# A change to a kernel

A Trainium2 kernel in Tile for eight cores. Each change is traced through the code before it is run; then its result is given, and at the end why.

## The inputs

From the reference program:

~~~python
D_MODEL = 1024
BATCH = 1
SEQ = 1024
DEPTH = 1
CHUNK = 64
Q_BLOCK = 128
SGU_CHUNK = 128
HEAD_DIM = 64
D_ATTN = D_MODEL // 2
N_ATTN_HEADS = D_ATTN // HEAD_DIM
D_SGU = D_MODEL // 2
SGU_GROUP_DIM = 64
N_SGU_GROUPS = D_SGU // SGU_GROUP_DIM
D_MIX = D_ATTN + D_SGU
D_IN = 3 * D_ATTN + N_ATTN_HEADS + 2 * D_SGU
D_FF = -(-8 * D_MODEL // (3 * 256)) * 256
EPS = 1e-6
D_MIX_2 = D_MODEL
SC_WIDTH = D_MIX_2 // 4
SC_GROUPS = 4
SC_KERNEL = 3
GDN_WIDTH = D_MIX_2 // 2
GDN_HEADS = 4
GDN_HEAD_DIM = GDN_WIDTH // GDN_HEADS
GDN_CONV = 4
GDN_CHUNK = 64
SB_WIDTH = D_MIX_2 - SC_WIDTH - GDN_WIDTH
SB_HEADS = 4
SB_HEAD_DIM = SB_WIDTH // SB_HEADS
SB_BLOCK = 128
D_FF_2 = 256 * ((8 * D_MODEL // 3 + 255) // 256)
FFN_CONV = 3
NORM_EPS = 1e-6
SPLIT_SIZES = (SC_WIDTH, SC_WIDTH, SC_WIDTH,
               GDN_WIDTH, GDN_WIDTH, GDN_WIDTH, GDN_WIDTH, GDN_HEADS, GDN_HEADS,
               SB_WIDTH, SB_WIDTH, SB_WIDTH)
_drawn_inputs = setup_float32
def setup_float32(seed=0):
    out = dict(first_inputs(seed))
    for name, value in second_inputs(seed + 1).items():
        if name != "x":
            out[name + "_2"] = value
    return out
def setup_float32(seed=0):
    import zlib
    import numpy as np
    out = dict(_drawn_inputs(seed))
    spreads = {}
    factors = {'sgu_ln_g': 3.972,
     'sgu_ln_b': 8.0,
     'w_gdn_norm_2': 8.0,
     'w_norm_ffn_2': 4.312,
     'w_norm_final_2': 2.784}
    for name, (base, spread) in spreads.items():
        noise = np.random.default_rng([zlib.crc32(name.encode()), seed]).standard_normal(out[name].shape)
        drawn = base * np.exp(spread * noise) if base else spread * noise
        out[name] = __import__('jax').numpy.asarray(drawn.astype(out[name].dtype))
    for name, factor in factors.items():
        out[name] = (out[name] * factor).astype(out[name].dtype)
    return out
def setup_inputs():
    return {k: jnp.asarray(v).astype(jnp.bfloat16) for k, v in setup_float32(0).items()}
~~~

## The kernel

This version passes the check below. Parts that the changes do not touch are left out, as marked.

~~~python
import numpy as np
import ml_dtypes
from concourse import mybir
import concourse.bass as bass
AF = mybir.ActivationFunctionType
ALU = mybir.AluOpType
AX = mybir.AxisListType
BF = mybir.dt.bfloat16
F32 = mybir.dt.float32
G = [list(range(8))]
NEG = -1.0e30
EPS = 1e-6
FF = 352
FT = [(0, 128), (128, 128), (256, 96)]
# ... lines 15 to 18 left out
def _consts():
    i = np.arange(128)
    r, c = i[:, None], i[None, :]
    ident = (r == c).astype(np.float32)
    ones = np.ones((128, 128), np.float32)
    cmask = np.where(c > r, NEG, 0.0)
    cmaskT = np.where(r > c, NEG, 0.0)
    negtri = np.where(r >= c, -1.0, 0.0)
    cb = [ident, ones, cmask, cmaskT, negtri, -ones]
    q = np.arange(64)
    p64 = (i % 64)[:, None]
    f64 = q[None, :]
    maskA = np.where(p64 <= f64, 0.0, NEG)
    maskU = np.where(p64 < f64, 0.0, NEG)
    id64 = (p64 == f64).astype(np.float32)
    cb += [np.concatenate([maskA, maskU], 1), np.concatenate([id64, id64], 1)]
    def um(m):
        return ((p64 // (2 * m) == f64 // (2 * m)) & (f64 % (2 * m) >= m) & (p64 % (2 * m) < m)).astype(np.float32)
    cb += [np.concatenate([um(1), um(2)], 1), np.concatenate([um(4), um(8)], 1), np.concatenate([um(16), um(32)], 1)]
    cb = np.concatenate(cb, 1).astype(ml_dtypes.bfloat16)
    tri = (r <= c).astype(np.float32)
    same = (r // 64 == c // 64)
    trig = ((r <= c) & same).astype(np.float32)
# ... lines 42 to 48 stand in the diff
    for core in range(8):
        p = core % 2
        for par in range(2):
            f = p if par == 0 else 1 - p
            sm[core, :, 2 * par] = np.maximum(strict, f)
            sm[core, :, 2 * par + 1] = f * strict
            fl[core, :, par] = f
            fl[core, :, 2 + par] = 1 - f
            fl[core, :, 4 + par] = 0.125 * f
            fl[core, :, 6 + par] = 0.125 * (1 - f)
    return cb, cf, sm.astype(ml_dtypes.bfloat16), fl
def bc(ap, shape):
    return ap.to_broadcast(shape)
def kernel(tc, ins, outs):
    nc = tc.nc
    V, S, T, GP, SY = nc.vector, nc.scalar, nc.tensor, nc.gpsimd, nc.sync
    out = outs[0]
    dbg_list = DBG
    def dbg(name, ap):
        if dbg_list is None:
            return
        d = nc.dram_tensor("dbg_" + name, list(ap.shape), ap.dtype)
        SY.dma_start(out=d[:], in_=ap)
        dbg_list.append("dbg_" + name)
    cb_np, cf_np, sm_np, fl_np = _consts()
    cb_d = nc.inline_tensor(cb_np, name="c_cb")
# ... lines 75 to 77 left out
    pid = SY.partition_id()
    pidv = V.partition_id()
    pidg = GP.partition_id()
    x = ins["x"][0]
    w_in = ins["w_in"][0].rearrange("(k p) n -> p k n", p=128)
    w_out = ins["w_out"][0].rearrange("(k p) n -> p k n", p=128)
    w_gu = ins["w_gate_up"][0].rearrange("(k p) n -> p k n", p=128)
    w_dn = ins["w_down"][0]
    w_mi = ins["w_mix_in_2"][0].rearrange("(k p) n -> p k n", p=128)
    w_mo = ins["w_mix_out_2"][0].rearrange("(k p) n -> p k n", p=128)
    w_up2 = ins["w_ffn_up_2"][0].rearrange("(k p) n -> p k n", p=128)
    w_dn2 = ins["w_ffn_down_2"][0]
    from contextlib import ExitStack
    es = ExitStack()
    with es:
        cp = es.enter_context(tc.sbuf_pool(name="cp", bufs=1))
        wp = es.enter_context(tc.sbuf_pool(name="wp", bufs=1))
        ap_ = es.enter_context(tc.sbuf_pool(name="act", bufs=1))
        rot = es.enter_context(tc.sbuf_pool(name="rot", bufs=2))
        ps = es.enter_context(tc.psum_pool(name="ps", bufs=1))
        def pt(shape, dt=F32, tag="A"):
            return ps.tile(shape, dt, name="ps" + tag, tag=tag, bufs=5 if tag == "A" else 3)
# ... lines 100 to 106 stand in the diff
        cmaskT = cb[:, 384:512]
        negtri = cb[:, 512:640]
        negones = cb[:, 640:768]
# ... lines 110 to 126 stand in the diff
        onesf = cf[:, 128:256]
        trig = cf[:, 256:384]
# ... lines 129 to 173 stand in the diff
        SY.dma_start(out=wo[:], in_=w_out)
        wgu = wp.tile([128, 8, 2 * FF], BF, name="wgu", tag="W11")
        SY.dma_start(out=wgu[:, :, 0:FF], in_=w_gu[:, :, bass.ds(pid * FF, FF)])
        SY.dma_start(out=wgu[:, :, FF:2 * FF], in_=w_gu[:, :, bass.ds(pid * FF + 2816, FF)])
# ... lines 178 to 183 stand in the diff
        alog = bcast("alog", ins["gdn_a_log_2"][0], 4)
        dtb = bcast("dtb", ins["gdn_dt_bias_2"][0], 4)
        smk = cp.tile([128, 4, 128], BF, name="smk")
# ... lines 187 to 194 stand in the diff
            SY.dma_start(out=wm[:, :, dst:dst + n], in_=w_mi[:, :, bass.ds(off, n)])
        ldm(0, hs * 128 + 768, 128)
        ldm(128, hs * 128 + 1280, 128)
        ldm(256, pid * 64 + 1792, 64)
        ldm(320, hs * 64 + 3336, 64)
        ldm(384, hs * 64 + 2824, 64)
        ldm(448, hs * 64 + 3080, 64)
        V.memset(wm[:, :, 512:544], 0.0)
        wab = cp.tile([128, 8, 8], BF, name="wab")
        SY.dma_start(out=wab[:], in_=w_mi[:, :, 2816:2824])
        ldm(544, pid * 32, 32)
        ldm(576, pid * 32 + 256, 32)
        ldm(608, pid * 32 + 512, 32)
        wgz = wp.tile([128, 8, 512], BF, name="wgz", tag="W16b")
        SY.dma_start(out=wgz[:], in_=w_mi[:, :, 2304:2816])
        wo2 = wp.tile([128, 8, 1024], BF, name="wo2", tag="W16a")
        SY.dma_start(out=wo2[:], in_=w_mo)
        wgu2 = wp.tile([128, 8, 2 * FF], BF, name="wgu2", tag="W16b")
        SY.dma_start(out=wgu2[:, :, 0:FF], in_=w_up2[:, :, bass.ds(pid * FF, FF)])
        SY.dma_start(out=wgu2[:, :, FF:2 * FF], in_=w_up2[:, :, bass.ds(pid * FF + 2816, FF)])
        wd2 = wp.tile([128, 3, 1024], BF, name="wd2", tag="W6")
        for i, (o, n) in enumerate(FT):
            SY.dma_start(out=wd2[0:n, i, :], in_=w_dn2[o:o + n, :])
        def rstd_small(ss, n, D, name):
            v = rot.tile([128, n], F32, name="rsv" + name)
            V.tensor_scalar(out=v[:], in0=ss, scalar1=1.0 / D, scalar2=EPS, op0=ALU.mult, op1=ALU.add)
            r = rot.tile([128, n], F32, name="rsr" + name)
            GP.tensor_tensor(out=r[:], in0=v[:], in1=nhalf[:, 0:n], op=ALU.pow)
            return r
# ... lines 224 to 227 left out
        junk = cp.tile([128, 1024], BF, name="junk")
        def norm_T(xf, gcol, name):
            s = sumsq(xf, name, junk[:])
            r = rstd_small(s[:], 1, 1024, name)
            xn = rot.tile([128, 1024], BF, name="xn")
            V.tensor_scalar(out=xn[:], in0=xf, scalar1=r[:], scalar2=None, op0=ALU.mult)
            return transp(xn, gcol, name)
        def transp(xn, gcol, name):
            o = rot.tile([128, 8, 128], BF, name="xnT", bufs=1)
            for i in range(4):
                pp = pt([128, 2, 128], BF)
                for k in range(2):
                    T.transpose(pp[:, k, :], xn[:, (2 * i + k) * 128:(2 * i + k + 1) * 128], ident)
                if gcol is None:
                    V.tensor_copy(o[:, 2 * i:2 * i + 2, :], pp[:])
                else:
                    V.tensor_tensor(out=o[:, 2 * i:2 * i + 2, :], in0=pp[:], in1=bc(gcol[:, 2 * i:2 * i + 2].unsqueeze(2), [128, 2, 128]), op=ALU.mult)
            return o
        def norm_ag(xf, gcol, name):
            s = sumsq(xf, name, junk[:])
            r = rstd_small(s[:], 1, 1024, name)
            xn = rot.tile([128, 1024], BF, name="xn", bufs=1)
            V.tensor_scalar(out=xn[:], in0=xf, scalar1=r[:], scalar2=None, op0=ALU.mult)
            own, got = [], []
            for i in range(4):
                own.append(rot.tile([128, 2, 128], BF, name="xnp%d" % i))
                got.append(ap_.tile([128, 8, 2, 128], BF, name="xg%s%d" % (name, i), tag="xg%d" % i))
            fl = "p r k t -> p r (k t)"
            with tc.collective(replica_groups=G, shared_outs=[g[:].rearrange(fl) for g in got], sems=4) as cc:
                ns = []
                for i in range(4):
                    pp = pt([128, 2, 128], BF)
                    for k in range(2):
                        T.transpose(pp[:, k, :], xn[:, (2 * i + k) * 128:(2 * i + k + 1) * 128], ident)
                    V.tensor_tensor(out=own[i][:], in0=pp[:], in1=bc(gcol[:, 2 * i:2 * i + 2].unsqueeze(2), [128, 2, 128]), op=ALU.mult)
                    ns.append(cc.remote_dma_broadcast_einops(got[i][:].rearrange(fl), own[i][:].rearrange("p k t -> p (k t)"), remote_sem=cc.sems[i], repeat="R p f -> S p R f"))
                for i in range(4):
                    cc.wait_inc(cc.sems[i], ns[i], acquire=[got[i][:].rearrange(fl)])
            return own, got
        def gmm(p, w, c0, n, got, h, ks):
            for k in ks:
                T.matmul(p[0:n, :], lhsT=w[:, k, c0:c0 + n], rhs=got[k // 2][:, 4 * h:4 * h + 4, k % 2, :], start=(k == 0), stop=(k == 7))
        def a2a(dst, src):
            with tc.collective(replica_groups=G, shared_outs=[dst], sems=1) as cc:
# ... lines 272 to 347 stand in the diff
                w = min(512, n - b0)
                pq = pt([128, 512])
                last = b0 + w == n
                T.matmul(pq[:, 0:w], lhsT=qT[:, t * 128:(t + 1) * 128], rhs=kT[:, b0:b0 + w], start=True, stop=not last)
                if last:
                    T.matmul(pq[:, w - 128:w], lhsT=ident, rhs=cmask, start=False, stop=True)
                parts.append((pq, b0, w))
            for i, (pq, b0, w) in enumerate(parts):
# ... lines 356 to 426 stand in the diff
                p = pt([128, 512])
                for k in range(8):
# ... lines 429 to 436 stand in the diff
            ys = [bF.tile([128, 8, 256], BF, name="ys%d" % c) for c in range(4)]
            yr = [ap_.tile([128, 8, 256], BF, name="yr%d" % c, tag="yr%d" % c) for c in range(4)]
            with tc.collective(replica_groups=G, shared_outs=[y[:] for y in yr], sems=4) as cc:
                ns = []
                for c in range(4):
                    for t2 in range(4):
                        p = pt([128, 2, 256])
                        for t in range(2):
                            for i, (o, n) in enumerate(FT):
                                T.matmul(p[:, t, :], lhsT=hT[0:n, i, (2 * t2 + t) * 128:(2 * t2 + t + 1) * 128], rhs=wd[0:n, i, c * 256:(c + 1) * 256], start=(i == 0), stop=(i == 2))
                        if t2 % 2:
                            S.activation(out=ys[c][:, 2 * t2:2 * t2 + 2, :], in_=p[:], func=AF.Copy)
                        else:
                            V.tensor_copy(ys[c][:, 2 * t2:2 * t2 + 2, :], p[:])
                    ns.append(cc.remote_dma_broadcast_einops(yr[c][:], ys[c][:], remote_sem=cc.sems[c], rearrange="R p S f -> S p R f"))
                for c in range(4):
                    cc.wait_inc(cc.sems[c], ns[c], acquire=[yr[c][:]])
            for c in range(4):
                p = pt([128, 256], tag="B")
                for r in range(8):
                    T.matmul(p[:], lhsT=ident, rhs=yr[c][:, r, :], start=(r == 0), stop=(r == 7))
                V.tensor_tensor(out=x2[:, c * 256:(c + 1) * 256], in0=p[:], in1=res[:, c * 256:(c + 1) * 256], op=ALU.add)
            return x2
        def gate_up(w, got, evac):
            order = [(i, gu) for i in range(3) for gu in range(2)]
# ... lines 462 to 467 left out
            for i in range(3):
                pp = [pt([128, 512]) for _ in range(2)]
# ... lines 470 to 473 left out
        bF = pool.enter_context(tc.sbuf_pool(name="bF1", bufs=1, reuse_waits="tile"))
        _, got = norm_ag(x1[:], g_ffn, "f1")
# ... lines 476 to 486 left out
        V.scalar_tensor_tensor(out=x3[:], in0=x2[:], scalar=r[:], in1=fg[:], op0=ALU.mult, op1=ALU.mult)
# ... lines 488 to 490 left out
        b2 = pool.enter_context(tc.sbuf_pool(name="b2", bufs=1, reuse_waits="tile"))
        r2 = pool.enter_context(tc.sbuf_pool(name="r2", bufs=2, reuse_waits="tile"))
        PEE, ACTE = mybir.EngineType.PE, mybir.EngineType.Activation
        own, got = norm_ag(x3[:], g_mix2, "m2")
        es2 = ExitStack()
        es2.enter_context(tc.manual_schedule(engines={ACTE, PEE}))
        def drain(g):
            for _ in g:
                pass
# ... lines 500 to 506 left out
        pz = pt([128, 512], tag="B")
# ... lines 508 to 517 left out
        S.activation(out=nea[:], in_=alog[:], func=AF.Exp)
        V.tensor_tensor(out=ab[:, 0:4], in0=pab[:, 0:4], in1=dtb[:], op=ALU.add)
        V.tensor_scalar(out=ab[:, 4:8], in0=pab[:, 4:8], scalar1=-1.0, scalar2=None, op0=ALU.mult)
        V.scalar_tensor_tensor(out=nab[:], in0=ab[:], scalar=-1.0, in1=ab[:], op0=ALU.mult, op1=ALU.min)
        S.activation(out=nab[:], in_=nab[:], func=AF.Exp)
        S.activation(out=nab[:], in_=nab[:], func=AF.Ln, bias=1.0)
        V.scalar_tensor_tensor(out=ab[:], in0=ab[:], scalar=0.0, in1=nab[:], op0=ALU.max, op1=ALU.add)
        gg = b2.tile([128, 4], F32, name="gg")
        V.scalar_tensor_tensor(out=gg[:], in0=ab[:, 0:4], scalar=-1.0, in1=nea[:], op0=ALU.mult, op1=ALU.mult)
# ... lines 527 to 535 left out
        V.tensor_tensor(out=rv[:, :, 1], in0=gc, in1=ab[:, 4:8], op=ALU.subtract)
        dx = b2.tile([128, 4, 2, 64], F32, name="dx", tag="f2")
        V.tensor_tensor(out=dx[:], in0=bc(id64f.unsqueeze(1).unsqueeze(1), [128, 4, 2, 64]), in1=bc(rv[:].unsqueeze(3), [128, 4, 2, 64]), op=ALU.mult)
        acc_step(1)
        pE = pt([128, 4, 2, 64], tag="B")
        T.matmul(pE[:], lhsT=ident, rhs=bc(maskAU.unsqueeze(1), [128, 4, 2, 64]), start=True, stop=False)
# ... lines 542 to 547 left out
        V.tensor_tensor(out=pre[:, :, 1], in0=gl, in1=gc, op=ALU.subtract)
        V.tensor_scalar(out=pre[:, :, 2], in0=ab[:, 4:8], scalar1=-1.0, scalar2=None, op0=ALU.mult)
# ... lines 550 to 552 left out
        V.tensor_tensor(out=Ex[:], in0=pE[:], in1=bc(gc.unsqueeze(2).unsqueeze(3), [128, 4, 2, 64]), op=ALU.subtract)
        for d in range(2):
            S.activation(out=gs4[:, :, d, 128:134], in_=pre[:], func=AF.Exp)
            S.activation(out=gs4[:, :, d, 0:128], in_=Ex[:].rearrange("p h k f -> p h (k f)"), func=AF.Exp)
        a2a(grcv[:], gsnd[:])
        S.activation(out=gz[:], in_=pz[:], func=AF.Silu)
        GP.tensor_tensor(out=gz[:].rearrange("p (h d) -> p h d", h=4), in0=gz[:].rearrange("p (h d) -> p h d", h=4),
                         in1=bc(wgn[:].unsqueeze(1), [128, 4, 128]), op=ALU.mult)
        EA, EU = grcv[:, :, 0:64], grcv[:, :, 64:128]
        def sE(i):
            return grcv[:, :, 128 + i]
        def egl(h, t):
# ... lines 565 to 574 stand in the diff
        gvc = b2.tile([64, 1024], BF, name="gvc")
        sT = b2.tile([128, 1024], BF, name="sT")
        scb = b2.tile([128, 1024], BF, name="scb")
        pr = b2.tile([64, 1026], BF, name="pr")
        for c in (cq, ck, cv):
            V.memset(c[:, 0:3], 0.0)
        V.memset(pr[32:64, 0:2], 0.0)
        uz = b2.tile([128, 2, 8, 64], BF, name="uz")
        GP.memset(uz[:], 0.0)
        def sl(h):
            return slice(h * 512, (h + 1) * 512)
        def slc(h):
            return slice(3 + h * 512, 3 + (h + 1) * 512)
        def evac(eng, dst, src):
            if eng is S:
                S.activation(out=dst, in_=src, func=AF.Copy)
            else:
                eng.tensor_copy(dst, src)
        def proj(c0, h, eng, dst):
            p = pt([128, 512], tag="B")
            for k in range(0, 8, 2):
                if k:
                    yield
                gmm(p, wm, c0, 128, got, h, (k, k + 1))
            evac(eng, dst, p[:])
# ... lines 600 to 626 left out
        def norms(hf):
            sq = r2.tile([128, 512], BF, name="sq2")
            V.tensor_tensor(out=sq[:], in0=qk[:, 1, sl(hf)], in1=qk[:, 1, sl(hf)], op=ALU.mult)
            pkks[hf] = pt([128, 4, 64], tag="A")
            for t, h, hp in blk(hf):
                c0 = (4 * hf + t) * 128 + h * 64
# ... lines 633 to 749 left out
        def outp(hf):
            ts_ = half(hf)
            pv = pt([128, 4, 64], tag="B")
# ... lines 753 to 771 left out
        def inner():
            sq = b2.tile([128, 1024], BF, name="sqq", tag="EL")
            V.tensor_tensor(out=sq[:], in0=qk[:, 0, :], in1=qk[:, 0, :], op=ALU.mult)
            pkq = pt([128, 8, 64], tag="B")
            for t in range(8):
                for h in range(2):
                    c0 = t * 128 + h * 64
                    T.matmul(pkq[64 * h:64 * h + 64, t, :], lhsT=qk[:, 1, c0:c0 + 64], rhs=qk[:, 0, c0:c0 + 64], start=True, stop=True)
            pl = pt([128, 8], tag="B")
# ... lines 781 to 864 left out
        drain(proj(0, 0, V, cq[:, slc(0)]))
        drain(conv(ck, qk[:, 1, sl(0)], 4, 128, 0, "A"))
        drain(conv(ck, qk[:, 1, sl(1)], 4, 128, 1, "A"))
        drain(conv(cv, gvc[:, sl(0)], 8, 64, 0, "B"))
# ... lines 869 to 872 left out
        drain(proj(0, 1, S, cq[:, slc(1)]))
        start(0)
        drain(conv(cv, gvc[:, sl(1)], 8, 64, 1, "B"))
# ... lines 876 to 911 left out
        po = [post(0), post(1)]
# ... lines 913 to 918 left out
        for _ in scan():
            fill(2)
        drain(f1)
        es2.close()
        es2.enter_context(tc.manual_schedule(engines={ACTE}))
        drain(outp(1))
        drain(outp(0))
        drain(sconv())
        drain(f2)
        for i in range(4):
            drain(sbpv(i))
# ... lines 930 to 935 left out
        mg = rot.tile([128, 1024], BF, name="xn", bufs=1)
        og4 = recv2[:, :, 0:64]
        sqo = b2.tile([128, 8, 64], F32, name="sqo", tag="EL")
        V.tensor_tensor(out=sqo[:], in0=og4, in1=og4, op=ALU.mult)
        so = b2.tile([128, 4], F32, name="so")
        V.tensor_reduce(out=so[:], in_=sqo[:].rearrange("p (h two) d -> p h (two d)", two=2), axis=AX.X, op=ALU.add)
        ro = rstd_small(so[:], 4, 128, "go")
        t1 = b2.tile([128, 512], F32, name="t1", tag="EU")
        V.tensor_tensor(out=t1[:].rearrange("p (h two d) -> p h two d", h=4, two=2), in0=og4.rearrange("p (h two) d -> p h two d", two=2),
                        in1=gz[:].rearrange("p (h two d) -> p h two d", h=4, two=2), op=ALU.mult)
        V.tensor_tensor(out=mg[:, 256:768].rearrange("p (h d) -> p h d", h=4), in0=t1[:].rearrange("p (h d) -> p h d", h=4),
                        in1=bc(ro[:].unsqueeze(2), [128, 4, 128]), op=ALU.mult)
        V.tensor_copy(mg[:, 0:256].rearrange("p (r d) -> p r d", r=8), recv2[:, :, 128:160])
        sbv = recv2[:, :, 64:128].rearrange("p (h two) d -> p h two d", two=2)
        V.tensor_tensor(out=mg[:, 768:1024].rearrange("p (h d) -> p h d", h=4), in0=sbv[:, :, 0, :], in1=sbv[:, :, 1, :], op=ALU.add)
        mT = transp(mg, None, "mg2")
        x4 = outproj(mT, wo2, x3, "x4", "xb")
        dbg("x4", x4[:])
        pool.close()
        pool = es.enter_context(ExitStack())
        bF = pool.enter_context(tc.sbuf_pool(name="bF2", bufs=1, reuse_waits="tile"))
        rF = pool.enter_context(tc.sbuf_pool(name="rF", bufs=2, reuse_waits="tile"))
        _, got = norm_ag(x4[:], g_ffn2, "f2")
        hT2 = bF.tile([128, 3, 1024], BF, name="hT2")
        ub = [[bF.tile([128, 1026], BF, name="ub%d%d" % (i, gu)) for gu in range(2)] for i in range(3)]
        for i in range(3):
            for gu in range(2):
                GP.memset(ub[i][gu][:, 0:2], 0.0)
        def evac2(h, i, pg, pu):
            n = FT[i][1]
            cu = []
            for gu, p in enumerate((pg, pu)):
# ... lines 968 to 974 stand in the diff
                    V.scalar_tensor_tensor(out=t0[0:n, :], in0=b[0:n, o + tap:o + tap + 512], scalar=w[tap], in1=t0[0:n, :], op0=ALU.mult, op1=ALU.add)
                cu.append(t0)
            S.activation(out=cu[0][0:n, :], in_=cu[0][0:n, :], func=AF.Silu)
            V.tensor_tensor(out=hT2[0:n, i, o:o + 512], in0=cu[0][0:n, :], in1=cu[1][0:n, :], op=ALU.mult)
        gate_up(wgu2, got, evac2)
        x5 = down_reduce(bF, hT2, wd2, x4, "x5", "xa")
        s = sumsq(x5[:], "fn2", junk[:])
        r = rstd_small(s[:], 1, 1024, "fn2")
        xf = cp.tile([128, 1024], BF, name="xf")
        V.scalar_tensor_tensor(out=xf[:], in0=x5[:], scalar=r[:], in1=fg2[:], op0=ALU.mult, op1=ALU.mult)
        fin = ap_.tile([128, 8, 1024], BF, name="fin", tag="A16a")
        with tc.collective(replica_groups=G, shared_outs=[fin[:]], sems=1) as cc:
            n = cc.remote_dma_broadcast_einops(fin[:], xf[:], remote_sem=cc.sems[0], repeat="R p f -> S p R f")
            cc.wait_inc(cc.sems[0], n, acquire=[fin[:]])
        SY.dma_start(out=out[0].rearrange("(r p) n -> p r n", p=128), in_=fin[:])
~~~

## The check

Each version is built for the chip and then run in the instruction-level simulator with its race detector on. The run must end, and the outputs must be finite and agree with the reference within bounds. A version can fail by a data race, a semaphore race, a deadlock, NaN or inf, wrong values, a read of memory that it has not written, or a refusal by the build. The simulator fills memory that was never written with NaN and refuses most reads of bytes that still belong to an earlier tile. Tile gives a tile its slot at its first write; tiles of one tag take their slots in the order in which the code first writes them, while other ready work may be reordered; a deadlock over slots is found when the kernel is built.

## Change 1, to the kernel above

~~~diff
--- before.py
+++ after.py
@@ -42,7 +42,7 @@
     bd = same.astype(np.float32)
     h0 = np.where(r < 64, 1.0, 0.0) * ones
     h1 = np.where(r >= 64, 1.0, 0.0) * ones
-    cf = np.concatenate([tri, ones, trig, bd, h0, h1, ident, id64, np.full((128, 8), -0.5), np.full((128, 8), 0.5)], 1).astype(np.float32)
+    cf = np.concatenate([tri, ones, trig, bd, h0, h1, id64, np.full((128, 8), -0.5), np.full((128, 8), 0.5)], 1).astype(np.float32)
     strict = (r < c).astype(np.float32)
     sm = np.zeros((8, 128, 4, 128), np.float32)
     fl = np.zeros((8, 128, 8), np.float32)
@@ -100,7 +100,7 @@
         pool = es.enter_context(ExitStack())
         b1 = pool.enter_context(tc.sbuf_pool(name="b1", bufs=1, reuse_waits="tile"))
         cb = cp.tile([128, cb_np.shape[1]], BF, name="cb")
-        SY.dma_start(out=cb[:], in_=cb_d[:, :])
+        SY.dma_start(out=cb[:, 0:256], in_=cb_d[:, 0:256])
         ident = cb[:, 0:128]
         onesb = cb[:, 128:256]
         cmask = cb[:, 256:384]
@@ -110,17 +110,28 @@
         maskAU = cb[:, 768:896].rearrange("p (a f) -> p a f", a=2)
         id64b = cb[:, 960:1024]
         UM = cb[:, 1024:1408].rearrange("p (l f) -> p l f", l=6)
+        R1 = b1.tile([32, 128], BF, name="R1")
+        RT1 = cp.tile([128, 32], F32, name="RT1")
+        S.dma_start(out=R1[0:8, :], in_=ins["mix_norm_g"][0].rearrange("(k p) -> k p", p=128))
+        S.dma_start(out=R1[8:16, :], in_=ins["out_norm_g"][0].rearrange("(k p) -> k p", p=128))
+        S.dma_start(out=R1[16:24, :], in_=ins["ffn_norm_g"][0].rearrange("(k p) -> k p", p=128))
+        S.dma_start(out=R1[24:32, :], in_=ins["b_s"][0])
+        g_mix, g_out, g_ffn, bsT = RT1[:, 0:8], RT1[:, 8:16], RT1[:, 16:24], RT1[:, 24:32]
+        wall = b1.tile([128, 8, 193], BF, name="wall")
+        for i in range(3):
+            SY.dma_start(out=wall[:, :, i * 64:(i + 1) * 64], in_=w_in[:, :, bass.ds(pid * 64 + 512 * i, 64)])
+        SY.dma_start(out=wall[:, :, 192:193], in_=w_in[:, :, bass.ds(pid + 1536, 1)])
         xT = ap_.tile([128, 8, 1024], BF, name="xT", tag="A16a")
         for k in range(8):
             SY.dma_start_transpose(out=xT[:, k, :], in_=x[:, k * 128:(k + 1) * 128])
-        wqk = b1.tile([128, 8, 128], BF, name="wqk")
-        wvf = b1.tile([128, 8, 65], BF, name="wvf")
-        SY.dma_start(out=wqk[:, :, 0:64], in_=w_in[:, :, bass.ds(pid * 64, 64)])
-        SY.dma_start(out=wqk[:, :, 64:128], in_=w_in[:, :, bass.ds(pid * 64 + 512, 64)])
-        SY.dma_start(out=wvf[:, :, 0:64], in_=w_in[:, :, bass.ds(pid * 64 + 1024, 64)])
-        SY.dma_start(out=wvf[:, :, 64:65], in_=w_in[:, :, bass.ds(pid + 1536, 1)])
-        wsT = b1.tile([128, 8, 128], BF, name="wsT")
-        SY.dma_start_transpose(out=wsT[:].rearrange("p g i -> p (g i)"), in_=ins["w_s"][0].rearrange("g i j -> (g i) j"))
+        SY.dma_start(out=cb[:, 256:], in_=cb_d[:, 256:])
+        epsb = cp.tile([128, 1], F32, name="epsb")
+        V.memset(epsb[:], EPS)
+        def bcast(name, ap, n, pl=cp, eng=GP):
+            t = pl.tile([128, n], BF, name=name)
+            eng.dma_start(out=t[:], in_=ap.partition_broadcast(128))
+            return t
+        bfv = bcast("bfv", ins["b_f"][0][bass.ds(pidg, 1)], 1)
         cf = cp.tile([128, cf_np.shape[1]], F32, name="cf")
         GP.dma_start(out=cf[:], in_=cf_d[:, :])
         trif = cf[:, 0:128]
@@ -129,45 +140,17 @@
         bdf = cf[:, 384:512]
         h0f = cf[:, 512:640]
         h1f = cf[:, 640:768]
-        identf = cf[:, 768:896]
-        id64f = cf[:, 896:960]
-        nhalf = cf[:, 960:968]
-        phalf = cf[:, 968:976]
-        R = cp.tile([96, 128], BF, name="R")
-        V.memset(R[:], 0.0)
-        def row(i, n, ap):
-            GP.dma_start(out=R[i:i + n, 0:ap.shape[-1]], in_=ap)
-        row(0, 8, ins["mix_norm_g"][0].rearrange("(k p) -> k p", p=128))
-        row(8, 8, ins["out_norm_g"][0].rearrange("(k p) -> k p", p=128))
-        row(16, 8, ins["ffn_norm_g"][0].rearrange("(k p) -> k p", p=128))
-        row(24, 8, ins["b_s"][0])
-        row(32, 8, ins["w_norm_mix_2"][0].rearrange("(k p) -> k p", p=128))
-        row(40, 8, ins["w_norm_ffn_2"][0].rearrange("(k p) -> k p", p=128))
-        cvw = ins["w_gdn_conv_2"][0]
-        head = pidg // 2
-        row(48, 4, cvw[:, bass.ds(head * 128, 128)])
-        row(52, 4, cvw[:, bass.ds(head * 128 + 512, 128)])
-        row(56, 4, cvw[:, bass.ds(pidg * 64 + 1024, 64)])
-        GP.dma_start(out=R[60:63, 32:64], in_=ins["w_sconv_2"][0][:, bass.ds(pidg * 32, 32)])
-        fcw = ins["w_ffn_conv_2"][0]
-        for gu in range(2):
-            for i, (o, n) in enumerate(FT):
-                row(64 + gu * 9 + i * 3, 3, fcw[:, bass.ds(pidg * FF + (2816 * gu + o), n)])
-        RT = cp.tile([128, 96], F32, name="RT")
-        prt = pt([128, 96], BF)
-        T.transpose(prt[:], R[:], ident[0:96, 0:96])
-        V.tensor_copy(RT[:], prt[:])
-        g_mix, g_out, g_ffn, bsT = RT[:, 0:8], RT[:, 8:16], RT[:, 16:24], RT[:, 24:32]
-        g_mix2, g_ffn2 = RT[:, 32:40], RT[:, 40:48]
-        def bcast(name, ap, n, pl=cp, eng=GP):
-            t = pl.tile([128, n], BF, name=name)
-            eng.dma_start(out=t[:], in_=ap.partition_broadcast(128))
-            return t
-        bfv = bcast("bfv", ins["b_f"][0][bass.ds(pidg, 1)], 1)
+        id64f = cf[:, 768:832]
+        nhalf = cf[:, 832:840]
+        phalf = cf[:, 840:848]
+        wz = wp.tile([128, 8, 1024], BF, name="wz", tag="W16a")
+        SY.dma_start(out=wz[:, :, 512:1024], in_=w_in[:, :, 2056:2568])
+        SY.dma_start(out=wz[:, :, 0:512], in_=w_in[:, :, 1544:2056])
+        wsT = b1.tile([128, 8, 128], BF, name="wsT")
+        SY.dma_start_transpose(out=wsT[:].rearrange("p g i -> p (g i)"), in_=ins["w_s"][0].rearrange("g i j -> (g i) j"))
+        V.memset(wsT[64:128, :, 0:64], 0.0)
         lng = bcast("lng", ins["sgu_ln_g"][0], 512, b1)
         lnb = bcast("lnb", ins["sgu_ln_b"][0], 512, b1)
-        wz = wp.tile([128, 8, 1024], BF, name="wz", tag="W16a")
-        SY.dma_start(out=wz[:], in_=w_in[:, :, 1544:2568])
         xown = b1.tile([128, 1024], BF, name="xown")
         SY.dma_start(out=xown[:], in_=x[bass.ds(pid * 128, 128), :])
         wo = wp.tile([128, 8, 1024], BF, name="wo", tag="W16b")
@@ -178,6 +161,24 @@
         wd = wp.tile([128, 3, 1024], BF, name="wd", tag="W6")
         for i, (o, n) in enumerate(FT):
             SY.dma_start(out=wd[0:n, i, :], in_=w_dn[o:o + n, :])
+        R = b1.tile([64, 128], BF, name="R")
+        V.memset(R[:], 0.0)
+        def row(i, n, ap):
+            GP.dma_start(out=R[i:i + n, 0:ap.shape[-1]], in_=ap)
+        row(0, 8, ins["w_norm_mix_2"][0].rearrange("(k p) -> k p", p=128))
+        row(8, 8, ins["w_norm_ffn_2"][0].rearrange("(k p) -> k p", p=128))
+        cvw = ins["w_gdn_conv_2"][0]
+        head = pidg // 2
+        row(16, 4, cvw[:, bass.ds(head * 128, 128)])
+        row(20, 4, cvw[:, bass.ds(head * 128 + 512, 128)])
+        row(24, 4, cvw[:, bass.ds(pidg * 64 + 1024, 64)])
+        GP.dma_start(out=R[28:31, 32:64], in_=ins["w_sconv_2"][0][:, bass.ds(pidg * 32, 32)])
+        fcw = ins["w_ffn_conv_2"][0]
+        for gu in range(2):
+            for i, (o, n) in enumerate(FT):
+                row(32 + gu * 9 + i * 3, 3, fcw[:, bass.ds(pidg * FF + (2816 * gu + o), n)])
+        RT = cp.tile([128, 64], F32, name="RT")
+        g_mix2, g_ffn2 = RT[:, 0:8], RT[:, 8:16]
         fg = bcast("fg", ins["final_norm_g"][:], 1024)
         fg2 = bcast("fg2", ins["w_norm_final_2"][:], 1024)
         wgn = bcast("wgn", ins["w_gdn_norm_2"][0], 128)
@@ -187,8 +188,6 @@
         GP.dma_start(out=smk[:], in_=sm_d[bass.ds(pidg, 1)].squeeze(0))
         flg = cp.tile([128, 8], F32, name="flg")
         GP.dma_start(out=flg[:], in_=fl_d[bass.ds(pidg, 1)].squeeze(0))
-        epsb = cp.tile([128, 1], F32, name="epsb")
-        V.memset(epsb[:], EPS)
         hs = pid // 2
         wm = wp.tile([128, 8, 640], BF, name="wm", tag="W11")
         def ldm(dst, off, n):
@@ -272,76 +271,93 @@
                 (s,) = cc.sems
                 n = cc.remote_dma_broadcast_einops(dst, src, remote_sem=s, rearrange="R p S f -> S p R f")
                 cc.wait_inc(s, n, acquire=[dst])
-        xs = [ap_.tile([128, 2, 1024], BF, name="xs%d" % i, tag="xg%d" % i) for i in range(4)]
+        PEE, ACTE = mybir.EngineType.PE, mybir.EngineType.Activation
+        es1 = ExitStack()
+        es1.enter_context(tc.manual_schedule(engines={ACTE, PEE}))
+        prt = pt([128, 32], BF)
+        T.transpose(prt[:], R1[:], ident[0:32, 0:32])
+        V.tensor_copy(RT1[:], prt[:])
+        S.preload_act_table_set("natural_log_exp_and_others")
         pss = [pt([128, 512]) for _ in range(2)]
+        pqk = [pt([128, 512]) for _ in range(2)]
+        pcl = pt([128, 8])
+        pvf = [pt([128, 4, 65], tag="B") for _ in range(2)]
         for k in range(8):
             sq = b1.tile([128, 1024], BF, name="sq", bufs=2)
             V.tensor_tensor(out=sq[:], in0=xT[:, k, :], in1=xT[:, k, :], op=ALU.mult)
-            V.tensor_scalar(out=xs[k // 2][:, k % 2, :], in0=xT[:, k, :], scalar1=g_mix[:, k:k + 1], scalar2=None, op0=ALU.mult)
+            V.tensor_scalar(out=wall[:, k, :], in0=wall[:, k, :], scalar1=g_mix[:, k:k + 1], scalar2=None, op0=ALU.mult)
+            st = dict(start=(k == 0), stop=(k == 7))
             for h in range(2):
-                T.matmul(pss[h][:], lhsT=onesb, rhs=sq[:, h * 512:(h + 1) * 512], start=(k == 0), stop=(k == 7))
+                T.matmul(pqk[h][:], lhsT=wall[:, k, 0:128], rhs=xT[:, k, h * 512:(h + 1) * 512], **st)
+            for t in range(8):
+                T.matmul(pvf[t // 4][:, t % 4, :], lhsT=xT[:, k, t * 128:(t + 1) * 128], rhs=wall[:, k, 128:193], start=(k == 0 and t % 4 == 0), stop=(k == 7 and t % 4 == 3))
+            for t in range(8):
+                T.matmul(pcl[:, t:t + 1], lhsT=sq[:, t * 128:(t + 1) * 128], rhs=onesb[:, 0:1], start=(k == 0 and t == 0), stop=(k == 7 and t == 7))
+            for h in range(2):
+                T.matmul(pss[h][:], lhsT=onesb, rhs=sq[:, h * 512:(h + 1) * 512], **st)
+        rt = b1.tile([128, 8], F32, name="rt")
+        S.activation(out=rt[:], in_=pcl[:], func=AF.Ln, scale=1.0 / 1024, bias=epsb[:])
+        S.activation(out=rt[:], in_=rt[:], func=AF.Exp, scale=-0.5)
         rbc = b1.tile([128, 1024], F32, name="rbc")
-        for h in range(2):
-            S.activation(out=rbc[:, h * 512:(h + 1) * 512], in_=pss[h][:], func=AF.Ln, scale=1.0 / 1024, bias=epsb[:])
-        S.activation(out=rbc[:], in_=rbc[:], func=AF.Exp, scale=-0.5)
+        def rows(h):
+            sl_ = slice(h * 512, (h + 1) * 512)
+            S.activation(out=rbc[:, sl_], in_=pss[h][:], func=AF.Ln, scale=1.0 / 1024, bias=epsb[:])
+            S.activation(out=rbc[:, sl_], in_=rbc[:, sl_], func=AF.Exp, scale=-0.5)
         qT = b1.tile([64, 1024], BF, name="qT", tag="t2b")
         kT = b1.tile([64, 1024], BF, name="kT", tag="t2c")
-        for h in range(2):
-            pqk = pt([128, 512])
-            for k in range(8):
-                T.matmul(pqk[:], lhsT=wqk[:, k, :], rhs=xs[k // 2][:, k % 2, h * 512:(h + 1) * 512], start=(k == 0), stop=(k == 7))
-            sl = slice(h * 512, (h + 1) * 512)
-            V.scalar_tensor_tensor(out=qT[:, sl], in0=pqk[0:64, :], scalar=0.125, in1=rbc[0:64, sl], op0=ALU.mult, op1=ALU.mult)
-            V.tensor_tensor(out=kT[:, sl], in0=pqk[64:128, :], in1=rbc[64:128, sl], op=ALU.mult)
-        prt2 = pt([128, 8])
-        for t in range(8):
-            T.matmul(prt2[:, t:t + 1], lhsT=rbc[0:1, t * 128:(t + 1) * 128], rhs=onesf[0:1, 0:1], start=True, stop=True)
-        rt = b1.tile([128, 8], F32, name="rt")
-        V.tensor_copy(rt[:], prt2[:])
-        vaug = b1.tile([128, 8, 65], BF, name="vaug")
-        V.memset(vaug[:, :, 64:65], 1.0)
+        def qk_evac(h):
+            sl_ = slice(h * 512, (h + 1) * 512)
+            V.scalar_tensor_tensor(out=qT[:, sl_], in0=pqk[h][0:64, :], scalar=0.125, in1=rbc[0:64, sl_], op0=ALU.mult, op1=ALU.mult)
+            V.tensor_tensor(out=kT[:, sl_], in0=pqk[h][64:128, :], in1=rbc[64:128, sl_], op=ALU.mult)
+        rows(0)
         flog = b1.tile([128, 8], F32, name="flog")
         for hh in range(2):
-            pv = pt([128, 4, 65])
-            for t4 in range(4):
-                t = hh * 4 + t4
-                for k in range(8):
-                    T.matmul(pv[:, t4, :], lhsT=xs[k // 2][:, k % 2, t * 128:(t + 1) * 128], rhs=wvf[:, k, :], start=(k == 0), stop=(k == 7))
-            V.tensor_tensor(out=vaug[:, hh * 4:hh * 4 + 4, 0:64], in0=pv[:, :, 0:64], in1=bc(rt[:, hh * 4:hh * 4 + 4].unsqueeze(2), [128, 4, 64]), op=ALU.mult)
-            V.tensor_tensor(out=flog[:, hh * 4:hh * 4 + 4].unsqueeze(2), in0=pv[:, :, 64:65], in1=rt[:, hh * 4:hh * 4 + 4].unsqueeze(2), op=ALU.mult)
+            V.tensor_tensor(out=flog[:, hh * 4:hh * 4 + 4].unsqueeze(2), in0=pvf[hh][:, :, 64:65], in1=rt[:, hh * 4:hh * 4 + 4].unsqueeze(2), op=ALU.mult)
         V.tensor_scalar(out=flog[:], in0=flog[:], scalar1=bfv[:], scalar2=None, op0=ALU.add)
         fa = b1.tile([128, 8], F32, name="fa")
-        S.activation(out=fa[:], in_=flog[:], func=AF.Abs)
-        S.activation(out=fa[:], in_=fa[:], func=AF.Exp, scale=-1.0)
+        V.scalar_tensor_tensor(out=fa[:], in0=flog[:], scalar=-1.0, in1=flog[:], op0=ALU.mult, op1=ALU.min)
+        S.activation(out=fa[:], in_=fa[:], func=AF.Exp)
         S.activation(out=fa[:], in_=fa[:], func=AF.Ln, bias=1.0)
         lf = b1.tile([128, 8], F32, name="lf")
         V.scalar_tensor_tensor(out=lf[:], in0=flog[:], scalar=0.0, in1=fa[:], op0=ALU.min, op1=ALU.subtract)
         lfi = b1.tile([128, 8], F32, name="lfi")
         V.tensor_tensor_scan(out=lfi[:], data0=onesf[:, 0:8], data1=lf[:], initial=0.0, op0=ALU.mult, op1=ALU.add)
         V.tensor_tensor(out=lfi[:], in0=lfi[:], in1=lf[:], op=ALU.subtract)
-        pc = pt([128, 8])
+        pc = pt([128, 8], tag="B")
         T.matmul(pc[:], lhsT=trif, rhs=lf[:], start=True, stop=False)
         T.matmul(pc[:], lhsT=onesf, rhs=lfi[:], start=False, stop=True)
         cneg = b1.tile([128, 8], F32, name="cneg")
         V.tensor_scalar(out=cneg[:], in0=pc[:], scalar1=-1.0, scalar2=None, op0=ALU.mult)
-        chi = b1.tile([128, 8], BF, name="chi")
-        V.tensor_copy(chi[:], cneg[:])
-        clo = b1.tile([128, 8], BF, name="clo")
-        V.tensor_tensor(out=clo[:], in0=cneg[:], in1=chi[:], op=ALU.subtract)
+        chl = b1.tile([128, 2, 8], BF, name="chl")
+        V.tensor_copy(chl[:, 0, :], cneg[:])
+        V.tensor_tensor(out=chl[:, 1, :], in0=cneg[:], in1=chl[:, 0, :], op=ALU.subtract)
+        qk_evac(0)
+        rows(1)
         cbc = b1.tile([128, 1024], F32, name="cbc", tag="f4")
-        dgs = []
-        for nm, src in (("dgh", chi), ("dgl", clo)):
-            dg = b1.tile([128, 8, 128], BF, name=nm, tag=nm)
-            V.tensor_tensor(out=dg[:], in0=bc(ident.unsqueeze(1), [128, 8, 128]), in1=bc(src[:].unsqueeze(2), [128, 8, 128]), op=ALU.mult)
-            dgs.append(dg)
-        for h in range(2):
-            pb = pt([128, 512])
-            for n, dg in enumerate(dgs):
-                T.matmul(pb[:], lhsT=onesb, rhs=dg[:, h * 4:h * 4 + 4, :], start=(n == 0), stop=(n == 1))
+        def cbcast(h):
+            pb = pt([128, 512], tag="B")
+            for n in range(2):
+                dg = b1.tile([128, 4, 128], BF, name="dg%d%d" % (h, n), tag="dg%d" % n)
+                V.tensor_tensor(out=dg[:], in0=bc(ident.unsqueeze(1), [128, 4, 128]), in1=bc(chl[:, n, h * 4:h * 4 + 4].unsqueeze(2), [128, 4, 128]), op=ALU.mult)
+                T.matmul(pb[:], lhsT=onesb, rhs=dg[:], start=(n == 0), stop=(n == 1))
             S.activation(out=cbc[:, h * 512:(h + 1) * 512], in_=pb[:], func=AF.Copy)
+        xo = b1.tile([128, 8, 128], BF, name="xo")
+        V.tensor_tensor(out=xo[:], in0=xT[:, :, bass.ds(pidv * 128, 128)], in1=bc(g_mix.unsqueeze(2), [128, 8, 128]), op=ALU.mult)
+        rto = b1.tile([128, 1], F32, name="rto")
+        V.tensor_copy(rto[:], rt[:, bass.ds(pidv, 1)])
+        pz = [None, None]
+        def zproj(h):
+            pz[h] = pt([128, 512], tag="B")
+            for k in range(8):
+                T.matmul(pz[h][:], lhsT=xo[:, k, :], rhs=wz[:, k, h * 512:(h + 1) * 512], start=(k == 0), stop=(k == 7))
+                if k % 2:
+                    yield
+        def drain(g):
+            for _ in g:
+                pass
         nd = b1.tile([128, 8, 128], BF, name="nd", tag="t2a")
         mx = b1.tile([128, 16], F32, name="mx")
-        for t in range(8):
+        def rowmax(t):
             n = (t + 1) * 128
             parts = []
             for b0 in range(0, n, 512):
@@ -356,71 +372,130 @@
                 V.tensor_tensor_reduce(out=junk[:, 0:w], in0=pq[:, 0:w], in1=cbc[:, b0:b0 + w], scale=1.0,
                                        scalar=(-3.0e38 if i == 0 else mx[:, 2 * t:2 * t + 1]), op0=ALU.add, op1=ALU.max,
                                        accum_out=mx[:, 2 * t + i:2 * t + i + 1])
-            m = mx[:, 2 * t + len(parts) - 1:2 * t + len(parts)]
-            V.tensor_scalar(out=nd[:, t, :], in0=ident, scalar1=m, scalar2=-1.0, op0=ALU.mult, op1=ALU.mult)
-        PT = ap_.tile([128, 8, 1024], BF, name="PT", tag="A16a")
+            return mx[:, 2 * t + len(parts) - 1:2 * t + len(parts)]
+        def ndiag(t, m):
+            S.activation(out=nd[:, t, :], in_=ident, func=AF.Copy, scale=m)
+        PTt = [ap_.tile([128, 2, 1024], BF, name="PT%d" % i, tag="xg%d" % i) for i in range(4)]
         asend = b1.tile([128, 8, 64], BF, name="asend")
-        for h in range(2):
-            for j in range(4 * h + 4):
-                q0 = max(j, 4 * h)
-                nq = (4 * h + 4 - q0) * 128
-                c0 = q0 * 128
-                pq = pt([128, 512])
-                T.matmul(pq[:, 0:nq], lhsT=kT[:, j * 128:(j + 1) * 128], rhs=qT[:, c0:c0 + nq], start=True, stop=False)
-                if q0 == j:
-                    T.matmul(pq[:, 0:128], lhsT=ident, rhs=cmaskT, start=False, stop=False)
-                T.matmul(pq[:, 0:nq], lhsT=onesb, rhs=nd[:, q0:4 * h + 4, :], start=False, stop=True)
-                S.activation(out=PT[:, j, c0:c0 + nq], in_=pq[:, 0:nq], func=AF.Exp, bias=cneg[:, j:j + 1])
-            for t in range(4 * h, 4 * h + 4):
-                po = pt([128, 65])
-                for j in range(t + 1):
-                    T.matmul(po[:], lhsT=PT[:, j, t * 128:(t + 1) * 128], rhs=vaug[:, j, :], start=(j == 0), stop=(j == t))
-                rc = rot.tile([128, 1], F32, name="rc")
-                V.reciprocal(rc[:], po[:, 64:65])
-                V.tensor_scalar(out=asend[:, t, :], in0=po[:, 0:64], scalar1=rc[:], scalar2=None, op0=ALU.mult)
-        dbg("qT", qT[:]); dbg("kT", kT[:]); dbg("vaug", vaug[:]); dbg("cneg", cneg[:]); dbg("asend", asend[:])
+        vaug = b1.tile([128, 8, 65], BF, name="vaug")
+        def probs(h, j):
+            q0 = max(j, 4 * h)
+            nq = (4 * h + 4 - q0) * 128
+            c0 = q0 * 128
+            pq = pt([128, 512])
+            T.matmul(pq[:, 0:nq], lhsT=kT[:, j * 128:(j + 1) * 128], rhs=qT[:, c0:c0 + nq], start=True, stop=False)
+            if q0 == j:
+                T.matmul(pq[:, 0:128], lhsT=ident, rhs=cmaskT, start=False, stop=False)
+            T.matmul(pq[:, 0:nq], lhsT=negones, rhs=nd[:, q0:4 * h + 4, :], start=False, stop=True)
+            S.activation(out=PTt[j // 2][:, j % 2, c0:c0 + nq], in_=pq[:, 0:nq], func=AF.Exp, bias=cneg[:, j:j + 1])
+        def attend(t):
+            po = pt([128, 65])
+            for j in range(t + 1):
+                T.matmul(po[:], lhsT=PTt[j // 2][:, j % 2, t * 128:(t + 1) * 128], rhs=vaug[:, j, :], start=(j == 0), stop=(j == t))
+            rc = rot.tile([128, 1], F32, name="rc")
+            V.reciprocal(rc[:], po[:, 64:65])
+            V.tensor_scalar(out=asend[:, t, :], in0=po[:, 0:64], scalar1=rc[:], scalar2=None, op0=ALU.mult)
+        zu = b1.tile([128, 512], BF, name="zu")
+        zv = b1.tile([128, 512], F32, name="zv")
+        def gelu():
+            S.activation(out=zv[:], in_=pz[1][:], func=AF.Gelu, scale=rto[:])
+            S.activation(out=zu[:], in_=pz[0][:], func=AF.Gelu, scale=rto[:])
+        sg = b1.tile([128, 512], F32, name="sg")
+        mgs = b1.tile([128, 512], BF, name="mgs")
+        mTs = b1.tile([128, 4, 128], BF, name="mTs")
+        def sgu():
+            st6 = b1.tile([128, 6], F32, name="st6")
+            V.bn_stats(out=st6[:], in_=zv[:])
+            mv = b1.tile([128, 2], F32, name="mv")
+            V.bn_aggr(out=mv[:], in_=st6[:])
+            rl = rstd_small(mv[:, 1:2], 1, 1, "ln")
+            zn = b1.tile([128, 512], BF, name="zn")
+            V.tensor_scalar(out=zn[:], in0=zv[:], scalar1=mv[:, 0:1], scalar2=rl[:], op0=ALU.subtract, op1=ALU.mult)
+            V.tensor_tensor(out=zn[:], in0=zn[:], in1=lng[:], op=ALU.mult)
+            V.tensor_tensor(out=zn[:], in0=zn[:], in1=lnb[:], op=ALU.add)
+            yield
+            pm = pt([128, 8, 64], tag="B")
+            for g in range(8):
+                T.matmul(pm[:, g, :], lhsT=wsT[:, g, :], rhs=zn[:, g * 64:(g + 1) * 64], start=True, stop=True)
+            V.tensor_tensor(out=sg[:].rearrange("p (g d) -> p g d", g=8), in0=pm[:], in1=bc(bsT.unsqueeze(2), [128, 8, 64]), op=ALU.add)
+            V.tensor_tensor(out=sg[:], in0=sg[:], in1=zu[:], op=ALU.mult)
+            ss = b1.tile([128, 1], F32, name="ssg")
+            S.activation(out=junk[:, 0:512], in_=sg[:], func=AF.Square, accum_out=ss[:])
+            r = rstd_small(ss[:], 1, 512, "mgs")
+            V.tensor_scalar(out=mgs[:], in0=sg[:], scalar1=r[:], scalar2=None, op0=ALU.mult)
+            yield
+            pp = pt([128, 4, 128], BF, tag="B")
+            for k in range(4):
+                T.transpose(pp[:, k, :], mgs[:, k * 128:(k + 1) * 128], ident)
+            V.tensor_tensor(out=mTs[:], in0=pp[:], in1=bc(g_out[:, 4:8].unsqueeze(2), [128, 4, 128]), op=ALU.mult)
+            yield
+        x1 = cp.tile([128, 1024], F32, name="x1", tag="xa")
+        def sgu_out():
+            for h in range(2):
+                p = pt([128, 512], tag="B")
+                for k in range(4):
+                    T.matmul(p[:], lhsT=mTs[:, k, :], rhs=wo[:, 4 + k, h * 512:(h + 1) * 512], start=(k == 0), stop=(k == 3))
+                V.tensor_tensor(out=x1[:, h * 512:(h + 1) * 512], in0=p[:], in1=xown[:, h * 512:(h + 1) * 512], op=ALU.add)
+                yield
+        cbcast(0)
+        qk_evac(1)
+        z0, z1 = zproj(0), zproj(1)
+        ms = []
+        for t in range(4):
+            ms.append(rowmax(t))
+            next(z1, None)
+        cbcast(1)
+        for hh in range(2):
+            V.tensor_tensor(out=vaug[:, hh * 4:hh * 4 + 4, 0:64], in0=pvf[hh][:, :, 0:64], in1=bc(rt[:, hh * 4:hh * 4 + 4].unsqueeze(2), [128, 4, 64]), op=ALU.mult)
+        for t in range(4):
+            ndiag(t, ms[t])
+        ms.append(rowmax(4))
+        ms.append(rowmax(5))
+        for j in range(4):
+            probs(0, j)
+            next(z0, None)
+        ms.append(rowmax(6))
+        ms.append(rowmax(7))
+        drain(z1)
+        drain(z0)
+        gelu()
+        for t in range(4):
+            attend(t)
+        for t in range(4, 8):
+            ndiag(t, ms[t])
+        sg_ = sgu()
+        next(sg_)
+        S.preload_act_table_set("natural_log_exp_and_others")
+        for j in range(8):
+            probs(1, j)
+        next(sg_)
+        for t in range(4, 8):
+            attend(t)
         arecv = b1.tile([128, 8, 64], BF, name="arecv")
         a2a(arecv[:], asend[:])
-        xo = b1.tile([128, 8, 128], BF, name="xo")
-        for i in range(4):
-            V.tensor_copy(xo[:, 2 * i:2 * i + 2, :], xs[i][:, :, bass.ds(pidv * 128, 128)])
-        rto = b1.tile([128, 1], F32, name="rto")
-        V.tensor_copy(rto[:], rt[:, bass.ds(pidv, 1)])
-        zz = []
+        drain(sg_)
+        drain(sgu_out())
+        dbg("qT", qT[:]); dbg("kT", kT[:]); dbg("vaug", vaug[:]); dbg("cneg", cneg[:]); dbg("asend", asend[:])
+        dbg("sg", sg[:])
+        af = arecv[:].rearrange("p a b -> p (a b)")
+        ssa = b1.tile([128, 1], F32, name="ssa")
+        S.activation(out=junk[:, 512:1024], in_=af, func=AF.Square, accum_out=ssa[:])
+        ra = rstd_small(ssa[:], 1, 512, "mga")
+        pp = pt([128, 4, 128], BF)
+        for k in range(4):
+            T.transpose(pp[:, k, :], af[:, k * 128:(k + 1) * 128], ident)
+        mTa = b1.tile([128, 4, 128], BF, name="mTa")
+        V.tensor_tensor(out=mTa[:], in0=pp[:], in1=bc(g_out[:, 0:4].unsqueeze(2), [128, 4, 128]), op=ALU.mult)
         for h in range(2):
-            pz = pt([128, 512])
-            for k in range(8):
-                T.matmul(pz[:], lhsT=xo[:, k, :], rhs=wz[:, k, h * 512:(h + 1) * 512], start=(k == 0), stop=(k == 7))
-            z = b1.tile([128, 512], F32 if h else BF, name="z%d" % h)
-            S.activation(out=z[:], in_=pz[:], func=AF.Gelu, scale=rto[:])
-            zz.append(z)
-        zu, zv = zz
-        st6 = b1.tile([128, 6], F32, name="st6")
-        V.bn_stats(out=st6[:], in_=zv[:])
-        mv = b1.tile([128, 2], F32, name="mv")
-        V.bn_aggr(out=mv[:], in_=st6[:])
-        rl = rstd_small(mv[:, 1:2], 1, 1, "ln")
-        zn = b1.tile([128, 512], BF, name="zn")
-        V.tensor_scalar(out=zn[:], in0=zv[:], scalar1=mv[:, 0:1], scalar2=rl[:], op0=ALU.subtract, op1=ALU.mult)
-        V.tensor_tensor(out=zn[:], in0=zn[:], in1=lng[:], op=ALU.mult)
-        V.tensor_tensor(out=zn[:], in0=zn[:], in1=lnb[:], op=ALU.add)
-        V.memset(wsT[64:128, :, 0:64], 0.0)
-        pm = pt([128, 8, 64])
-        for g in range(8):
-            T.matmul(pm[:, g, :], lhsT=wsT[:, g, :], rhs=zn[:, g * 64:(g + 1) * 64], start=True, stop=True)
-        sg = b1.tile([128, 512], F32, name="sg")
-        V.tensor_tensor(out=sg[:].rearrange("p (g d) -> p g d", g=8), in0=pm[:], in1=bc(bsT.unsqueeze(2), [128, 8, 64]), op=ALU.add)
-        V.tensor_tensor(out=sg[:], in0=sg[:], in1=zu[:], op=ALU.mult)
-        dbg("sg", sg[:])
-        ss2 = b1.tile([128, 2], F32, name="ss2")
-        af = arecv[:].rearrange("p a b -> p (a b)")
-        S.activation(out=junk[:, 0:512], in_=sg[:], func=AF.Square, accum_out=ss2[:, 1:2])
-        S.activation(out=junk[:, 512:1024], in_=af, func=AF.Square, accum_out=ss2[:, 0:1])
-        r2 = rstd_small(ss2[:], 2, 512, "mg")
-        mg = rot.tile([128, 1024], BF, name="xn", bufs=1)
-        V.tensor_scalar(out=mg[:, 0:512], in0=af, scalar1=r2[:, 0:1], scalar2=None, op0=ALU.mult)
-        V.tensor_scalar(out=mg[:, 512:1024], in0=sg[:], scalar1=r2[:, 1:2], scalar2=None, op0=ALU.mult)
-        mT = transp(mg, g_out, "mg")
+            p = pt([128, 512])
+            for k in range(4):
+                T.matmul(p[:], lhsT=mTa[:, k, :], rhs=wo[:, k, h * 512:(h + 1) * 512], start=(k == 0), stop=(k == 3))
+            V.scalar_tensor_tensor(out=x1[:, h * 512:(h + 1) * 512], in0=p[:], scalar=ra[:], in1=x1[:, h * 512:(h + 1) * 512], op0=ALU.mult, op1=ALU.add)
+        es1.close()
+        prt = pt([128, 64], BF)
+        T.transpose(prt[:], R[:], ident[0:64, 0:64])
+        V.tensor_copy(RT[:], prt[:])
+        dbg("x1", x1[:])
         def outproj(mT, wo, res, name, tag):
             x1 = cp.tile([128, 1024], F32, name=name, tag=tag)
             for h in range(2):
@@ -429,8 +504,6 @@
                     T.matmul(p[:], lhsT=mT[:, k, :], rhs=wo[:, k, h * 512:(h + 1) * 512], start=(k == 0), stop=(k == 7))
                 V.tensor_tensor(out=x1[:, h * 512:(h + 1) * 512], in0=p[:], in1=res[:, h * 512:(h + 1) * 512], op=ALU.add)
             return x1
-        x1 = outproj(mT, wo, xown, "x1", "xa")
-        dbg("x1", x1[:])
         pool.close()
         def down_reduce(bF, hT, wd, res, name, tag):
             x2 = cp.tile([128, 1024], F32, name=name, tag=tag)
@@ -565,10 +638,10 @@
             return grcv[:, t, 132 + h:133 + h]
         dgw = b2.tile([128, 12, 128], BF, name="dgw")
         for i in range(12):
-            V.tensor_scalar(out=dgw[:, i, :], in0=ident, scalar1=RT[:, 48 + i:49 + i], scalar2=None, op0=ALU.mult)
+            V.tensor_scalar(out=dgw[:, i, :], in0=ident, scalar1=RT[:, 16 + i:17 + i], scalar2=None, op0=ALU.mult)
         dgs = b2.tile([64, 3, 32], BF, name="dgs")
         for i in range(3):
-            V.tensor_scalar(out=dgs[32:64, i, :], in0=cb[32:64, 32:64], scalar1=RT[32:64, 60 + i:61 + i], scalar2=None, op0=ALU.mult)
+            V.tensor_scalar(out=dgs[32:64, i, :], in0=cb[32:64, 32:64], scalar1=RT[32:64, 28 + i:29 + i], scalar2=None, op0=ALU.mult)
         cq = b2.tile([128, 1027], BF, name="cq", tag="g1")
         ck = b2.tile([128, 1027], BF, name="ck", tag="g2")
         cv = b2.tile([128, 1027], BF, name="cv")
@@ -968,7 +1041,7 @@
                 b = ub[i][gu]
                 S.activation(out=b[0:n, 2 + h * 512:2 + (h + 1) * 512], in_=p[0:n, :], func=AF.Copy)
                 t0 = rF.tile([128, 512], F32, name="uc%d" % gu)
-                w = [RT[0:n, 64 + gu * 9 + i * 3 + tap:65 + gu * 9 + i * 3 + tap] for tap in range(3)]
+                w = [RT[0:n, 32 + gu * 9 + i * 3 + tap:33 + gu * 9 + i * 3 + tap] for tap in range(3)]
                 o = h * 512
                 V.tensor_scalar(out=t0[0:n, :], in0=b[0:n, o:o + 512], scalar1=w[0], scalar2=None, op0=ALU.mult)
                 for tap in (1, 2):
~~~

### Trace

1. Hunks in order.
 - `cf` drops `ident`, so id64f, nhalf and phalf move to 768, 832 and 840.
 - `cb` loads in two DMAs split at column 256.
 - New `R1`/`RT1` (32 gain rows), `wall` [128,8,193], earlier `epsb`, `bcast` and `bfv`.
 - `wz` loads in halves; the `wsT` load and its memset move earlier.
 - `R` shrinks to 64 rows in b1, `RT` to [128,64].
 - First layer: `xs` goes, weights are scaled in place; ACT and PE get `manual_schedule`; PSUM tags A (5) and B (3) are reused in a new order; `PT` becomes four `PTt` on tags xg0 to xg3; `vaug`, `zproj`, `rowmax`, `ndiag`, `probs`, `attend` and `sgu` become functions or generators.
 - Merge and output projection are split into SGU and attention halves; x1 is built directly.
 - Second layer's `RT` indices move from 48, 60, 64 to 16, 28, 32.

2. Constants. Widths 6·128 = 768, then id64 64 → 832, then 8 → 840, then 8 → 848. The slices agree. `negones` is `cb[:, 640:768]`, the sixth 128-wide block, which is `-ones`, written by the `cb[:, 256:]` load. No index disagrees here.

3. `RT` rows. Rows 0-7 and 8-15 are gains; 16-19, 20-23, 24-27 convs; 28-30 sconv in columns 32:64; 32 + gu·9 + i·3, last trip gu=1, i=2: 47 to 49. `V.memset(R[:], 0.0)` covers row 31, rows 50-63 and short rows. Readers use `RT[:, 16 + i]` for i to 11 (27), `RT[32:64, 28 + i]`, and 32+9+6+2 = 49. They match. `R` is in b1 and is transposed before `pool.close()`.

4. `R1`. Four 8-row DMAs fill 0-7, 8-15, 16-23 and 24-31 across all 128 columns, so no memset is needed. The transpose puts bf16 into a bf16 `prt` [128,32], and the `RT1` slices of 8 match.

5. First loop, A slots. First writes: prt, pqk0, pqk1, pcl, pss0, pss1. That is six for five slots; pss1 waits for prt, whose reader is `V.tensor_copy(RT1[:], prt[:])`. The copy precedes the loop's weight scaling and depends on nothing later, so PE advances.

6. Are the accumulation groups sound? In `pvf[0]`, k=0, t=0 has start; t=1, 2, 3 at k=0 have none. The Trainium skill's PSUM page says the first start clears the whole bank's bits on the written quadrants, and a later matmul without it overwrites where bits are clear. Columns 65t to 65t+64 are disjoint, PE is kept in program order, and k=1 through 7 add. `pcl` does the same with column t: start at k=0, t=0 only. Sizes 4·65·4 = 1040 bytes and 32 bytes fit a bank. Each group is sound.

7. Numerics. `pcl[:, t]` is sq.T times ones, the token sum of squares by partition; `rt` is exp(-0.5·ln(ss/1024+eps)). `fa` is min(-f, f) = -|f|, then Exp and Ln(1+·). `ndiag` now writes +m·ident, and `probs` multiplies by `negones`: -m as before. `wall` columns 0:128 are q and k, 128:192 v, 192 the forget logit. `wz` halves 1544:2056 and 2056:2568 feed pz[0] and pz[1], used as zu and zv. The formulae hold.

8. B slots, a possible deadlock. Writers in order: pvf0, pvf1, pc, pb(0), pz[1], pb(1), pz[0]. If Vector keeps the written order, pc's reader is `cneg`, so pb(0) takes its slot; the ACT copy to cbc frees that for pz[1]. Then pvf0, pvf1 and pz[1] are all live when pb(1) wants a slot. The freeing lines are the `vaug[:, hh * 4:hh * 4 + 4, 0:64]` products, written after `cbcast(1)`. They run on Vector, which is not in `engines={ACTE, PEE}`, and need only pvf and rt, both finished. Ready Vector work can be reordered ahead, so pb(1) takes a released slot. pz[0] takes the other. Gelu later frees pz[1] and pz[0], before pm is written. No cycle is visible.

9. ACT against PE. ACT: cbc copies, ndiag 0-3, the Exps of probs(0,0) to (0,3), Gelu, ndiag 4-7, Exps of probs(1,·). PE: rowmax 0-3 with z1 pieces, pb(1), rowmax 4 and 5, probs(0,·) with z0, rowmax 6 and 7, attend 0-3. ndiag 0-3 needs rowmax 0-3, ahead on PE; rowmax(4) reads cbc 512:640, copied earlier on ACT. Four `next(z1)` reach k=7, and `drain` closes it. Every edge points backwards.

10. `PTt` coverage. For j, probs(0,j) writes columns j·128:512; probs(1,0) writes 512:1024; probs(1,7) writes 896:1024. attend(t) reads block column t for j ≤ t, all written. Is the other operand written too?

11. The other operand is `rhs=vaug[:, j, :]`, 65 columns. The old code had `V.memset(vaug[:, :, 64:65], 1.0)` beside the allocation; that line is removed. The new text has `vaug = b1.tile([128, 8, 65], BF, name="vaug")` followed at once by `def probs`. The added writes to vaug are only the two products, hh=0 covering blocks 0-3 and hh=1 blocks 4-7, both with `0:64`. pvf's column 64 goes to `flog`, not vaug. The memsets in the new first layer are `epsb`, `wsT` and `R`. The omitted ranges lie before this allocation, so they cannot name this tile.

12. Follow t=0: `T.matmul(po[:], lhsT=PTt[0][:, 0, 0:128], rhs=vaug[:, 0, :])` reads columns 0 through 64 of block 0. Column 64, two bytes per partition, has no writer on any schedule. po[:, 64] should be the softmax denominator; `V.reciprocal(rc[:], po[:, 64:65])` uses it and every asend row is multiplied by it. t=4 reads the missing column for j=0 to 4, and t=7 for all eight blocks. Under the check's rules those bytes are fresh NaN or belong to an earlier tile.

13. Remaining places. mTa and mTs multiply wo blocks 0-3 and 4-7; `ra` scales the attention half by row after projection, which is linear. x1 is fully written by `sgu_out` before the update. The x1 tag "xa" has no earlier tile in the printed code. `junk` is shared by rowmax and Square and is ordered by tile dependencies. Nothing fails ahead of attend there.

14. Weighing. Slot order, accumulation bits and index moves close. The missing ones column is certain on every schedule and is first met at attend(0), before the all-to-all. NaN in asend would only be its consequence. The forecast is a read of memory never written.

Verdict before the run: it reads memory that it has not written, or goes out of bounds (chance of passing: 3 in 100).

### Result

The version read memory that it had not written, or went out of bounds.

~~~text
concourse.bass_interp.WorkerFailure: Worker process crashed during simulation: 1 (exit code 1), 2 (exit code 1), 3 (exit code 1), 4 (exit code 1), 5 (exit code 1), 6 (exit code 1), 7 (exit code 1), 8 (exit code 1)
Worker 1 raised RuntimeError: Attempt to read data for sbuf tensor vaug_464 (id: 66) accessed memory that's partially uninitialized
(The other workers' errors are in this exception's `raised`, and on stderr.)
~~~

## Trying a fix

Steps 11 and 12 found this fault: the message's `vaug_464`, "partially uninitialized", is the tile of `rhs=vaug[:, j, :]` with columns 0 to 64, of which only `0:64` is written. A repair has to write ones into column 64 of all eight blocks before `attend(0)`; the allocation is the natural place.

~~~diff
--- before.py
+++ after.py
@@ -379,4 +379,5 @@
         asend = b1.tile([128, 8, 64], BF, name="asend")
         vaug = b1.tile([128, 8, 65], BF, name="vaug")
+        V.memset(vaug[:, :, 64:65], 1.0)
         def probs(h, j):
             q0 = max(j, 4 * h)
~~~

The memset fills column 64 of blocks 0 to 7 and the two products fill 0:64, so every read of `vaug` is covered and `po[:, 64:65]` is the denominator again. The tile's size is unchanged; its first write only moves earlier, in a tile of its own name in `b1`. The first fault ended the run at attend, so a slot race, a wrong value or an unwritten read in later code could still show; the printed lines give none. Chance of passing: 85 in 100.

The patched version passed the check.

The run confirms that the column of ones was the only fault the check meets; the patched version was not run on a chip. The patch cures the fault and gives up nothing of the change. Beside the two products would do too, if ahead of the attends. "all eight blocks before `attend(0)`" is too strict: `attend(0)` reads block 0. The message names no instruction, so "ended the run at attend" is likely, not shown.

## Why change 1 failed

The deciding rule, no read of bytes that nothing has written, comes from the stated check. Before the change the removed `V.memset(vaug[:, :, 64:65], 1.0)` protected these lines. A chip's result would most likely be wrong too (not run): the code would divide by a sum over whatever bytes lay there.

The trace in hindsight. The forecast was right, by the real cause. Steps 11 and 12 decided it.

Four side remarks are false. Step 1: "`vaug`, `zproj`, `rowmax`" and the rest "become functions or generators"; `vaug` stays a tile, and only the others are definitions. Step 1 also says that the `wsT` load moves earlier: only its memset does, since the load went from before `cf` to after `wz`. And the "32 gain rows" of `R1` are 24 gain rows and the 8 rows of `b_s`. Step 11: "The omitted ranges lie before this allocation"; several marked omissions come after it, in `gate_up` and the second layer. They follow the `attend` reads, so none could supply the write. None of the four touches the finding.

The recounted constants, `RT` rows, bank bytes and slot orders agree. The patched version, with only the memset added, passed, which settles the doubts of steps 5, 6, 8 and 9 as far as the check goes.

To carry over. When a rewrite moves a tile's allocation or any of its writes, list every removed write to it and match the union of the writes ahead of each read against the full slice that is read, constant columns such as a ones column included.
